# A change to a kernel

A Trainium2 kernel in raw Bass. Each change is traced through the code before it is run; then its result is given, and at the end why.

## The inputs

From the reference program:

~~~python
D_MODEL = 1024
BATCH = 1
SEQ = 256
DEPTH = 2
CONV_WIDTH = 512
CONV_HEADS = 8
CONV_HEAD_DIM = CONV_WIDTH // CONV_HEADS
CONV_K = 3
GMLP_WIDTH = 512
GMLP_HEADS = 4
GMLP_HEAD_DIM = GMLP_WIDTH // GMLP_HEADS
CHUNK = 128
MIX_WIDTH = CONV_WIDTH + GMLP_WIDTH
IN_PROJ_WIDTH = 3 * CONV_WIDTH + 2 * GMLP_WIDTH
D_FF_DENSE = 2816
N_EXPERTS = 8
TOP_K = 2
D_FF_EXPERT = 3584
N_DENSE = (DEPTH + 1) // 2
N_MOE = DEPTH // 2
ALPHA = (2 * DEPTH) ** 0.25
BETA = (8 * DEPTH) ** -0.25
LN_EPS = 1e-5
RMS_EPS = 1e-6
kernel_name = "hybrid_conv_sgu_moe_deepnorm"
_drawn_inputs = setup_inputs
def setup_inputs(seed: int = 0) -> dict:
    key = jax.random.key(seed)
    ks = jax.random.split(key, 24)
    n = jax.random.normal
    f32 = jnp.float32
    return {
        "x": n(ks[0], (BATCH, SEQ, D_MODEL), f32),
        "w_in": n(ks[1], (DEPTH, D_MODEL, IN_PROJ_WIDTH), f32) * D_MODEL ** -0.5,
        "conv_w": n(ks[2], (DEPTH, CONV_K, CONV_WIDTH), f32) * CONV_K ** -0.5,
        "v_g": 1.0 + 0.01 * n(ks[3], (DEPTH, GMLP_WIDTH), f32),
        "v_b": 0.01 * n(ks[4], (DEPTH, GMLP_WIDTH), f32),
        "w_s": n(ks[5], (DEPTH, GMLP_HEADS, CHUNK, CHUNK), f32) * CHUNK ** -0.5,
        "b_s": 1.0 + 0.01 * n(ks[6], (DEPTH, GMLP_HEADS, CHUNK), f32),
        "out_g": 1.0 + 0.01 * n(ks[7], (DEPTH, MIX_WIDTH), f32),
        "w_out": n(ks[8], (DEPTH, MIX_WIDTH, D_MODEL), f32) * (BETA * MIX_WIDTH ** -0.5),
        "ln1_g": 1.0 + 0.01 * n(ks[9], (DEPTH, D_MODEL), f32),
        "ln1_b": 0.01 * n(ks[10], (DEPTH, D_MODEL), f32),
        "ln2_g": 1.0 + 0.01 * n(ks[11], (DEPTH, D_MODEL), f32),
        "ln2_b": 0.01 * n(ks[12], (DEPTH, D_MODEL), f32),
        "w_gate": n(ks[13], (N_DENSE, D_MODEL, D_FF_DENSE), f32) * D_MODEL ** -0.5,
        "w_up": n(ks[14], (N_DENSE, D_MODEL, D_FF_DENSE), f32) * D_MODEL ** -0.5,
        "w_down": n(ks[15], (N_DENSE, D_FF_DENSE, D_MODEL), f32) * (BETA * D_FF_DENSE ** -0.5),
        "w_router": n(ks[16], (N_MOE, D_MODEL, N_EXPERTS), f32) * D_MODEL ** -0.5,
        "we_gate": n(ks[17], (N_MOE, N_EXPERTS, D_MODEL, D_FF_EXPERT), f32) * D_MODEL ** -0.5,
        "we_up": n(ks[18], (N_MOE, N_EXPERTS, D_MODEL, D_FF_EXPERT), f32) * D_MODEL ** -0.5,
        "we_down": n(ks[19], (N_MOE, N_EXPERTS, D_FF_EXPERT, D_MODEL), f32) * (BETA * D_FF_EXPERT ** -0.5),
    }
def setup_inputs(seed=0):
    import zlib
    import numpy as np
    out = dict(_drawn_inputs(seed))
    spreads = {}
    factors = {'v_g': 8.0,
     'v_b': 8.0,
     'b_s': 8.0,
     'out_g': 8.0,
     'ln1_g': 3.076,
     'ln1_b': 2.963,
     'ln2_g': 3.458,
     'ln2_b': 3.134}
    for name, (base, spread) in spreads.items():
        noise = np.random.default_rng([zlib.crc32(name.encode()), seed]).standard_normal(out[name].shape)
        drawn = base * np.exp(spread * noise) if base else spread * noise
        out[name] = __import__('jax').numpy.asarray(drawn.astype(out[name].dtype))
    for name, factor in factors.items():
        out[name] = (out[name] * factor).astype(out[name].dtype)
    return out
~~~

## The kernel

This version passes the check below. Parts that the changes do not touch are left out, as marked.

~~~python
import concourse.bass as bass
from concourse import mybir
from contextlib import ExitStack
P = 128
BANK = 512
DEPTH = 2
# ... lines 7 to 12 stand in the diff
    f32 = mybir.dt.float32
    f32r = mybir.dt.float32r
    i32 = mybir.dt.int32
    ALU = mybir.AluOpType
    ACT = mybir.ActivationFunctionType
    X = mybir.AxisListType.X
    ds = bass.ds
    _, TOK, D = x_in.shape
    NT = TOK // P
    KD = D // P
# ... lines 23 to 27 left out
    E = we_gate.shape[1]
# ... lines 29 to 39 left out
    N_STEPS = E * STEPS
# ... lines 41 to 58 left out
    with ctx:
        def sb(name, shape, dt=f32):
            return ctx.enter_context(nc.sbuf_tensor(name, shape, dt))
        def sem(name):
            return ctx.enter_context(nc.semaphore(name))
        raw = sb("raw", [P, RING, PIECE])
        w_hi = sb("w_hi", [P, PARTS, PIECE], f32r)
        w_lo = sb("w_lo", [P, PARTS, PIECE], f32r)
        x = sb("x", [P, NT, D])
        t_hi = sb("t_hi", [P, KD * TOK], f32r)
        t_lo = sb("t_lo", [P, KD * TOK], f32r)
        a_hi = sb("a_hi", [P, KD * TOK], f32r)
        a_lo = sb("a_lo", [P, KD * TOK], f32r)
        pick = sb("pick", [P, NT, 2, P], f32r)
        ln_rows = sb("ln_rows", [P, 2, D])
        y_work = sb("y_work", [P, KD * TOK])
        ident = sb("ident", [P, P])
        mean_conv = sb("mean_conv", [P, P])
        mean_gmlp = sb("mean_gmlp", [P, P])
        before = sb("before", [P, P], f32r)
        ones = sb("ones", [P, P], f32r)
        N_CHAN = DEPTH * (TAPS * CB + KD) + KD
        chan_rows = sb("chan_rows", [N_CHAN, P])
# ... lines 82 to 88 stand in the diff
        with ExitStack() as mixers:
            def early(name, shape):
                return mixers.enter_context(nc.sbuf_tensor(name, shape, f32))
            work = early("work", [P, 4112])
            v_rows = early("v_rows", [P, 2, GW])
            bs_rows = early("bs_rows", [P, DEPTH, HEADS, P])
            wsT = early("wsT", [P, DEPTH * HEADS, P])
        hT_hi = sb("hT_hi", [P, COL], f32r)
        hT_lo = sb("hT_lo", [P, COL], f32r)
        ys_hi = sb("ys_hi", [P, D], f32r)
        ys_lo = sb("ys_lo", [P, D], f32r)
        pickT = sb("pickT", [P, 2, TOK], f32r)
        third_hi = sb("third_hi", [P, KD, P], f32r)
        third_lo = sb("third_lo", [P, KD, P], f32r)
        v = work[:, 0:1024].rearrange("p (n c) -> p n c", n=NT)
        gmlp_sq = work[:, 0:1024].rearrange("p (c t) -> p c t", c=CB)
        cg = work[:, 1024:2048].rearrange("p (c t) -> p c t", c=CB)
        conv = cg
        q = work[:, 2048:3080].rearrange("p (c t) -> p c t", c=CB)
        conv_sq = work[:, 2048:3072].rearrange("p (c t) -> p c t", c=CB)
        zb = work[:, 3088:4112].rearrange("p (h n t) -> p h n t", h=HEADS, n=NT)
        zb2 = work[:, 3088:4112].rearrange("p (c t) -> p c t", c=CB)
        y = y_work[:, :].rearrange("p (c t) -> p c t", c=KD)
        ws_raw = y_work[:, 0:1024].rearrange("p (l s) -> p l s", s=P)
        silu_buf = y_work[:, 0:1024].rearrange("p (i c t) -> p i c t", i=2, c=2)
        h_buf = y_work[:, 1024:2048].rearrange("p (i c t) -> p i c t", i=2, c=2)
# ... lines 115 to 123 stand in the diff
        xT_hi, xT_lo, y_hi, y_lo = (
            a[:, :].rearrange("p (k t) -> p k t", k=KD) for a in (t_hi, t_lo, a_hi, a_lo))
        x_hi, x_lo = (a[:, :].rearrange("p (n d) -> p n d", n=NT) for a in (t_hi, t_lo))
        xg_hi, xg_lo = ([two[:, 0], two[:, 1], third[:]] for two, third in (
            (a[:, :].rearrange("p (i k t) -> p i k t", i=2, k=KD), third)
# ... lines 129 to 131 left out
        h_hi, h_lo = (a[:, 0:4 * TOK].rearrange("p (i b t) -> p i b t", i=2, b=2) for a in (a_hi, a_lo))
# ... lines 133 to 144 left out
        first_oh = small[:, 48:64].rearrange("p (n e) -> p n e", n=NT)
        second_oh = small[:, 64:80].rearrange("p (n e) -> p n e", n=NT)
        tmp_e = small[:, 80:96].rearrange("p (n e) -> p n e", n=NT)
        combine = small[:, 112:128].rearrange("p (n e) -> p n e", n=NT)
        place = small[:, 128:144]
        slot_of = small[:, 144:162].rearrange("p (n e) -> p n e", n=NT)
# ... lines 151 to 163 left out
        accp = ctx.enter_context(nc.psum_tensor("accp", [P, 4, BANK], f32))
        turn = ctx.enter_context(nc.psum_tensor("turn", [P, 4, BANK], f32))
# ... lines 166 to 171 left out
        slot_filled = [sem(f"slot_filled{i}") for i in range(RING)]
        rows_copied, h_turned = sem("rows_copied"), sem("h_turned")
        vrows_reloaded, ln_reloaded = sem("vrows_reloaded"), sem("ln_reloaded")
        hi_done, split_done, piece_used = sem("hi_done"), sem("split_done"), sem("piece_used")
        x_loaded = [[sem(f"x_loaded{n}{half}") for half in range(2)] for n in range(NT)]
        first_filled = [sem(f"first_filled{c}") for c in range(len(FIRST))]
        first_hi, first_split, v0_done = sem("first_hi"), sem("first_split"), sem("v0_done")
        ws_loaded, chan_loaded, vrows_loaded, bs_loaded, ln_loaded, wr_loaded = (
            sem(n) for n in ("ws_loaded", "chan_loaded", "vrows_loaded", "bs_loaded", "ln_loaded",
                             "wr_loaded"))
        ident_zero, ident_ready, consts_ready, before_ones, ws_masked, mean_conv_ready = (
            sem(n) for n in ("ident_zero", "ident_ready", "consts_ready", "before_ones", "ws_masked",
                             "mean_conv_ready"))
        x_transposed, ws_transposed, chan_transposed = sem("x_transposed"), sem("ws_transposed"), sem("chan_transposed")
        wsT_ready, chan_ready, xT_hi_ready, xT_ready = (
            sem(n) for n in ("wsT_ready", "chan_ready", "xT_hi_ready", "xT_ready"))
        z_done, v_gelu, v_var, v_rstd, v_ready, cg_ready, q_ready, zb_ready, y_conv_raw = (
            sem(n) for n in ("z_done", "v_gelu", "v_var", "v_rstd", "v_ready", "cg_ready", "q_ready", "zb_ready",
                             "y_conv_raw"))
        u_gelu, y_gmlp_raw, conv_squared, gmlp_squared = (
            sem(n) for n in ("u_gelu", "y_gmlp_raw", "conv_squared", "gmlp_squared"))
        conv_mean, gmlp_mean, rms_log, rms_ready, y_normed, y_hi_ready, y_ready = (
# ... lines 194 to 201 stand in the diff
                             "pick_ready", "x_hi_ready", "x_lo_ready"))
        gathered, xg_hi_ready, xg_lo_ready, xg_piece, xg_copied = (
            sem(n) for n in ("gathered", "xg_hi_ready", "xg_lo_ready", "xg_piece", "xg_copied"))
        slots_written, slots_read = sem("slots_written"), sem("slots_read")
        e_silu, e_h, e_hT, e_hT_hi, e_hT_lo, ys_hi_ready, ys_ready, scattered, acc_added = (
            sem(n) for n in ("e_silu", "e_h", "e_hT", "e_hT_hi", "e_hT_lo", "ys_hi_ready", "ys_ready", "scattered",
                             "acc_added"))
        over_loaded, over_hi, over_split, over_used, over_pick, over_gathered, over_xg = (
            sem(n) for n in ("over_loaded", "over_hi", "over_split", "over_used", "over_pick", "over_gathered",
                             "over_xg"))
        over_silu, over_h, over_hT, over_hT_hi, over_hT_lo, over_ys_hi, over_ys, over_scattered, over_added = (
            sem(n) for n in ("over_silu", "over_h", "over_hT", "over_hT_hi", "over_hT_lo", "over_ys_hi", "over_ys",
                             "over_scattered", "over_added"))
        half_summed, last_ys_hi, last_ys = sem("half_summed"), sem("last_ys_hi"), sem("last_ys")
        row_mean, row_squares, out_scaled, out_ready = (
            sem(n) for n in ("row_mean", "row_squares", "out_scaled", "out_ready"))
        over_sums = sem("over_sums")
        out_written, dve_step = sem("out_written"), sem("dve_step")
# ... lines 220 to 225 left out
        def transposed(build, n, half=1):
            return 2 * (NT * build + n) + half + 1
# ... lines 228 to 234 left out
        def gather_at(e, s, place):
            if e % 2 and e < E - 1 and (s, place) in PAIR:
                return e + 1, PAIR[s, place]
# ... lines 238 to 241 left out
        def _(sp):
# ... lines 243 to 271 left out
            def load_x(n):
                for half in range(2):
                    cols = slice(half * BANK, (half + 1) * BANK)
# ... lines 275 to 307 left out
            for i, (n, cols) in enumerate(((0, slice(0, D)), (1, slice(0, BANK)), (1, slice(BANK, D)))):
# ... lines 309 to 312 left out
        def _(pool):
            nc.gpsimd.memset(ident[:], 0.0).then_inc(ident_zero, 1)
            pool.wait_ge(ident_zero, 1)
            nc.gpsimd.affine_select(out=ident[:], in_=ident[:], compare_op=ALU.not_equal, fill=1.0, base=0,
                                    pattern=[[-1, P]], channel_multiplier=1).then_inc(ident_ready, 1)
# ... lines 318 to 333 stand in the diff
            def power(var_sem, rstd_sem, at, n):
                pool.wait_ge(var_sem, n)
                nc.gpsimd.tensor_tensor(rstd[:, at:at + 1], var_eps[:, at:at + 1], neg_half,
                                        ALU.pow).then_inc(rstd_sem, 1)
# ... lines 338 to 343 left out
            for l in range(DEPTH):
                for n in range(NT):
                    power(v_var, v_rstd, n, NT * l + n + 1)
                if l == 0:
                    pool.wait_ge(v_ready, NT)
# ... lines 349 to 354 stand in the diff
            for n in range(NT):
                power(ln_var, ln_rstd, 2 + n, 3 * NT + n + 1)
        @block.scalar
        def _(act):
# ... lines 359 to 375 left out
            def round_xT(build, n, half, source):
                nc.scalar.copy(xT_hi[:, 4 * half:4 * half + 4, n * P:(n + 1) * P], source).then_inc(xT_hi_ready, 1)
            def round_tile(build, n):
                for half in range(2):
                    act.wait_ge(x_transposed, transposed(build, n, half))
                    round_xT(build, n, half, turn[:, 2 * n + half, :].rearrange("p (k t) -> p k t", t=P))
            def first_parts(p):
                for c, (piece, k0, k1) in enumerate(FIRST):
                    if piece == p:
                        act.wait_ge(first_filled[c], 16)
                        part = slice(k0 * HALF, k1 * HALF)
# ... lines 387 to 391 left out
            for l in range(DEPTH):
# ... lines 393 to 424 left out
                if l == 0:
                    act.wait_ge(consts_ready, 1)
# ... lines 427 to 497 left out
            def round_last_h():
                act.wait_ge(e_hT, N_STEPS)
                for half in range(2):
# ... lines 501 to 503 left out
                    cols = slice(half * HALF, (half + 1) * HALF)
# ... lines 505 to 511 left out
            def copy_tokens(e, j):
                act.wait_ge(xg_piece, copied(e - 1) + j + 1)
                ks = slice(2 * (j % 4), 2 * (j % 4) + 2)
# ... lines 515 to 518 left out
            def tokens_at(e, s, place):
                at = gather_at(e, s, place)
# ... lines 521 to 550 left out
            def finish_rounding():
                for c in range(2):
                    cols = slice(c * BANK, (c + 1) * BANK)
# ... lines 554 to 559 left out
            def overflow(e):
# ... lines 561 to 574 left out
                nc.scalar.copy(pickT[:, 0, :], accp[:, 3, 0:TOK]).then_inc(over_xg, 1)
# ... lines 576 to 590 left out
            fullest = act.value_load(most_i[0:1, 0:1], min_val=0, max_val=TOK)
# ... lines 592 to 594 left out
            with act.Else():
                finish_rounding()
                act.wait_ge(*split_of(MOE_AT + MOE_PIECES - 1))
                act.wait_ge(acc_added, added(E))
                with act.Fori(0, E) as e:
# ... lines 600 to 602 left out
        def _(dve):
            steps = [0]
            def step(ins):
                steps[0] += 1
                ins.then_inc(dve_step, 1)
                dve.wait_ge(dve_step, steps[0])
            def rest_of(out, whole, hi):
                return nc.vector.tensor_tensor(out, whole, hi.bitcast(f32), ALU.subtract)
            def split_lo(p):
                dve.wait_ge(hi_done, p - 1)
                rest_of(w_lo[:, p % PARTS, :], raw[:, p % RING, :], w_hi[:, p % PARTS, :]).then_inc(split_done, 1)
            def splits(first, last):
                for p in range(first, last + 1):
                    split_lo(p)
            def used(p):
                dve.wait_ge(piece_used, upto(p))
            def rest_of_xT(build, n, half, source):
                dve.wait_ge(xT_hi_ready, transposed(build, n, half))
                at = slice(n * P, (n + 1) * P)
                rest_of(xT_lo[:, 4 * half:4 * half + 4, at], source,
                        xT_hi[:, 4 * half:4 * half + 4, at]).then_inc(xT_ready, 1)
            def rest_of_tile(build, n):
                for half in range(2):
                    rest_of_xT(build, n, half, turn[:, 2 * n + half, :].rearrange("p (k t) -> p k t", t=P))
            def statistics(rows_ap, n, at, width, eps, var_sem):
                for i in range(width // 512):
                    last = nc.vector.bn_stats(stats[:, 6 * i:6 * i + 6], rows_ap[:, i * 512:(i + 1) * 512])
                step(last)
                variance(n, at, width // 512, eps, var_sem)
            def variance(n, at, parts, eps, var_sem):
                step(nc.vector.bn_aggr(mv[n], stats[:, 0:6 * parts]))
                nc.vector.tensor_scalar_add(var_eps[:, at:at + 1], mv[n][:, 1:2], eps).then_inc(var_sem, 1)
            def layer_norm(number, last_piece, between=None):
                def sums(n, half):
# ... lines 637 to 642 left out
                    cols = slice(half * BANK, (half + 1) * BANK)
                    step(nc.vector.scalar_tensor_tensor(out=x[:, n, cols], in0=x[:, n, cols], scalar=ALPHA,
                                                        in1=accp[:, 2 * n + half, :], op0=ALU.mult, op1=ALU.add))
                    return nc.vector.bn_stats(stats[:, 6 * half:6 * half + 6], x[:, n, cols])
                def normalise(n):
                    variance(n, 2 + n, 2, LN_EPS, ln_var)
                    for half in range(2):
                        cols = slice(half * BANK, (half + 1) * BANK)
                        last = nc.vector.scalar_tensor_tensor(out=x[:, n, cols], in0=x[:, n, cols],
                                                              scalar=mv[n][:, 0:1], in1=ln_rows[:, 0, cols],
                                                              op0=ALU.subtract, op1=ALU.mult)
                    step(last)
                    dve.wait_ge(ln_rstd, NT * number + n + 1)
                    for half in range(2):
                        cols = slice(half * BANK, (half + 1) * BANK)
                        nc.vector.scalar_tensor_tensor(out=x[:, n, cols], in0=x[:, n, cols],
                                                       scalar=rstd[:, 2 + n:3 + n], in1=ln_rows[:, 1, cols],
                                                       op0=ALU.mult, op1=ALU.add).then_inc(ln_norm, 1)
                build = number + 1
                dve.wait_ge(*((ln_reloaded, 32 * number) if number else (ln_loaded, 32)))
                sums(0, 0)
                step(sums(0, 1))
# ... lines 665 to 668 left out
                rest_of_tile(build, 0)
                step(sums(1, 1))
                normalise(1)
                rest_of_tile(build, 1)
            def negative_mean(n):
                nc.vector.tensor_scalar(neg_mean[:, n:n + 1], row_sums[:, 2 * n:2 * n + 1],
                                        row_sums[:, 2 * n + 1:2 * n + 2], -1.0 / D, ALU.add, ALU.mult).then_inc(row_mean, 1)
            def router_sum(n, half):
# ... lines 677 to 681 left out
                cols = slice(half * BANK, (half + 1) * BANK)
                step(nc.vector.scalar_tensor_tensor(out=x[:, n, cols], in0=x[:, n, cols], scalar=ALPHA,
                                                    in1=accp[:, 2 * n + half, :], op0=ALU.mult, op1=ALU.add,
                                                    accum_out=row_sums[:, 2 * n + half:2 * n + half + 1]))
            def centre(n):
                negative_mean(n)
                dve.wait_ge(row_mean, n + 1)
                for half in range(2):
                    cols = slice(half * BANK, (half + 1) * BANK)
                    nc.vector.scalar_tensor_tensor(out=centred[:, n, cols], in0=x[:, n, cols],
                                                   scalar=neg_mean[:, n:n + 1], in1=ln_rows[:, 0, cols],
                                                   op0=ALU.add, op1=ALU.mult).then_inc(centred_ready, 1)
            def finish_tile(n):
                dve.wait_ge(centred_ready, 2 * n + 2)
                dve.wait_ge(ln_rstd, NT * 2 + n + 1)
                nc.vector.scalar_tensor_tensor(out=x[:, n, :], in0=centred[:, n, :], scalar=rstd[:, 2 + n:3 + n],
                                               in1=ln_rows[:, 1, :], op0=ALU.mult, op1=ALU.add).then_inc(ln_norm, 2)
            def choose(e):
                for n in range(NT):
                    last = nc.vector.tensor_scalar(pick[:, n, e % 2, :], slot_iota[:, 0:P], slot_of[:, n, e:e + 1],
                                                   None, ALU.is_equal)
                last.then_inc(pick_ready, 1)
            step(nc.vector.memset(mean_conv[:], 0.0))
# ... lines 705 to 708 left out
            def first_part(c):
                p, k0, k1 = FIRST[c]
                dve.wait_ge(first_hi, c + 1)
                part = slice(k0 * HALF, k1 * HALF)
# ... lines 713 to 715 left out
                first_part(half)
            first_part(2)
            first_part(3)
            rest_of_tile(0, 1)
# ... lines 720 to 729 stand in the diff
                dve.wait_ge(vrows_reloaded if l else vrows_loaded, 32)
# ... lines 731 to 742 stand in the diff
                    dve.wait_ge(ws_transposed, 1)
                    nc.vector.tensor_copy(wsT[:], accp[:, 2:4, :].rearrange("p b (l s) -> p (b l) s",
                                                                           s=P)).then_inc(wsT_ready, 1)
                for i in range(2):
                    split_lo(at + 6 + i)
                    dve.wait_ge(cg_ready, 2 * l + i + 1)
                    used(at + 4 + i)
                    nc.vector.tensor_tensor(q[:, 2 * i:2 * i + 2, 2:], turn_half[:, 2 * i:2 * i + 2, :],
                                            cg[:, 2 * i:2 * i + 2, :], ALU.mult).then_inc(q_ready, 1)
                split_lo(at + 8)
# ... lines 753 to 755 left out
                for c in range(CB):
                    last = nc.vector.tensor_scalar(conv[:, c, :], q[:, c, 0:TOK], tap_col(l, 0, c), None, ALU.mult)
                step(last)
                for k in range(1, TAPS):
                    for c in range(CB):
                        last = nc.vector.scalar_tensor_tensor(out=conv[:, c, :], in0=q[:, c, k:k + TOK],
                                                              scalar=tap_col(l, k, c), in1=conv[:, c, :],
                                                              op0=ALU.mult, op1=ALU.add)
                    step(last)
                split_lo(at + 9)
                for i in range(2):
                    used(at + 6 + i)
                    nc.vector.tensor_tensor(y[:, 2 * i:2 * i + 2, :], turn_half[:, 4 + 2 * i:6 + 2 * i, :],
                                            conv[:, 2 * i:2 * i + 2, :], ALU.mult).then_inc(y_conv_raw, 1)
                splits(at + 10, at + 12)
                def over_rms(group, buf):
                    c0 = CB * group
                    for i in range(2):
                        dve.wait_ge(rms_ready, 4 * l + 2 * group + i + 1)
                        for c in (2 * i, 2 * i + 1):
                            last = nc.vector.scalar_tensor_tensor(out=y[:, c0 + c, :], in0=y[:, c0 + c, :],
                                                                  scalar=out_g_col(l, c0 + c), in1=buf[:, c, :],
                                                                  op0=ALU.mult, op1=ALU.mult)
# ... lines 779 to 785 left out
                for i in range(2):
                    for n in range(NT):
                        last = nc.vector.tensor_tensor(zb[:, 2 * i:2 * i + 2, n, :],
                                                       acc_half[:, CB + 2 * i:CB + 2 * i + 2, n * P:(n + 1) * P],
                                                       bs_rows[:, l, 2 * i:2 * i + 2, :], ALU.add)
# ... lines 791 to 796 left out
                for i in range(2):
                    dve.wait_ge(u_gelu, 2 * l + i + 1)
                    nc.vector.tensor_tensor(y[:, CB + 2 * i:CB + 2 * i + 2, :], y[:, CB + 2 * i:CB + 2 * i + 2, :],
                                            zb2[:, 2 * i:2 * i + 2, :], ALU.mult).then_inc(y_gmlp_raw, 1)
                split_lo(at + 13)
                dve.wait_ge(y_gmlp_raw, 2 * l + 2)
                over_rms(1, zb2)
                rest_of_y(1, 0)
                split_lo(at + 14)
                rest_of_y(1, 1)
                split_lo(at + 15)
# ... lines 808 to 813 stand in the diff
                    nc.vector.tensor_reduce(bias_part, bias_terms.rearrange("p k e -> p e k"), X,
                                            ALU.add).then_inc(bias_summed, 1)
                    for j in range(GROUPS):
                        p = DENSE_AT + 3 * j + 3
                        if j:
                            split_lo(p)
                        up = accp[:, 0:2, HALF:BANK] if j == 0 else turn_half[:, 4 * (j % 2) + 2:4 * (j % 2) + 4, :]
                        dve.wait_ge(silu_ready, j + 1)
                        used(dense_up(j))
                        nc.vector.tensor_tensor(h_buf[:, j % 2], up, silu_buf[:, j % 2], ALU.mult).then_inc(h_whole, 1)
                        if j < GROUPS - 1:
                            split_lo(p + 1)
                        if j == 0:
                            dve.wait_ge(bias_spread, 1)
                            nc.vector.tensor_copy(router_bias, accp[:, 3, 0:E]).then_inc(bias_ready, 1)
# ... lines 829 to 831 left out
                        if j < GROUPS - 1:
                            split_lo(p + 2)
                    layer_norm(1, MIX1_AT - 1, lambda: split_lo(MIX1_AT + 1))
# ... lines 835 to 847 left out
            def low_rows(n, cols):
                dve.wait_ge(x_hi_ready, n + 1)
                rest_of(x_lo[:, n, cols], x[:, n, cols], x_hi[:, n, cols]).then_inc(x_lo_ready, 1)
            def bcast(a):
                return a.unsqueeze(2).to_broadcast([P, NT, E])
            for n in range(NT):
                dve.wait_ge(logits_done, n + 1)
                last = nc.vector.scalar_tensor_tensor(out=logits[:, n, :], in0=accp[:, n, 0:E],
                                                      scalar=rstd[:, 2 + n:3 + n], in1=router_bias,
                                                      op0=ALU.mult, op1=ALU.add)
# ... lines 858 to 888 stand in the diff
                                      pairs_lo[:, 2 * b:2 * b + 2]).then_inc(xg_lo_ready, 1)
            step(nc.vector.tensor_tensor(tmp_e, second_oh, first_oh, ALU.subtract))
            step(nc.vector.tensor_tensor(tmp_e, tmp_e, logits, ALU.mult))
            nc.vector.tensor_reduce(gap, tmp_e, X, ALU.add).then_inc(gap_ready, 1)
            splits(MOE_AT + 2, MOE_AT + 3)
            dve.wait_ge(gap_exp, 1)
            step(nc.vector.tensor_scalar_add(den, exp_gap, 1.0))
            step(nc.vector.reciprocal(g_first, den))
            step(nc.vector.tensor_tensor(g_second, exp_gap, g_first, ALU.mult))
            nc.vector.tensor_tensor(combine, first_oh, bcast(g_first), ALU.mult)
            step(nc.vector.tensor_tensor(tmp_e, second_oh, bcast(g_second), ALU.mult))
            step(nc.vector.tensor_tensor(combine, combine, tmp_e, ALU.add))
            def times_up(i):
                dve.wait_ge(e_silu, i + 1)
                used(step_at(i) + 3)
                nc.vector.tensor_tensor(h_e[:, i % 2, :], turn[:, 2 * (i % 2) + 1, :], silu_e[:, i % 2, :],
                                        ALU.mult).then_inc(e_h, 1)
# ... lines 906 to 908 left out
            def rest_of_last_h():
                for half in range(2):
                    dve.wait_ge(e_hT_hi, N_STEPS + half)
                    cols = slice(half * HALF, (half + 1) * HALF)
# ... lines 913 to 916 left out
            def accumulate(e, j, bank):
                n, half = SCATTER[j]
                cols = slice(half * BANK, (half + 1) * BANK)
                dve.wait_ge(acc_added, added(e))
                dve.wait_ge(scattered, 4 * e + j + 1)
                nc.vector.scalar_tensor_tensor(out=x[:, n, cols], in0=bank, scalar=combine[:, n, e:e + 1],
                                               in1=x[:, n, cols], op0=ALU.mult, op1=ALU.add).then_inc(acc_added, 1)
            def after_up(i):
# ... lines 925 to 927 left out
                if s == STEPS - 1 and e % 2 == 0 and e < E - 2:
# ... lines 929 to 937 left out
            for i in range(N_STEPS):
# ... lines 939 to 945 left out
                else:
                    split_lo(b + 4)
                times_up(i)
                after_up(i)
            split_lo(MOE_AT + MOE_PIECES - 1)
            rest_of_last_h()
            def finish_experts(means):
                dve.wait_ge(acc_added, added(E - 1))
                for c in range(2):
                    cols = slice(c * BANK, (c + 1) * BANK)
                    dve.wait_ge(last_ys_hi, c + 1)
                    rest_of(ys_lo[:, cols], accp[:, c, :], ys_hi[:, cols]).then_inc(last_ys, 1)
                    for n in range(NT):
                        dve.wait_ge(scattered, 4 * (E - 1) + 2 * c + n + 1)
                        nc.vector.scalar_tensor_tensor(out=x[:, n, cols], in0=turn[:, 2 * n + c, :],
                                                       scalar=combine[:, n, E - 1:E], in1=x[:, n, cols],
                                                       op0=ALU.mult, op1=ALU.add,
                                                       accum_out=row_sums[:, 2 * n + c:2 * n + c + 1]).then_inc(
                                                           acc_added, 1)
                        if c and means:
                            dve.wait_ge(acc_added, added(E - 1, 3 + n))
                            negative_mean(n)
            def finish_rows():
                dve.wait_ge(ln_reloaded, 32 * 3)
                dve.wait_ge(e_hT, N_STEPS)
                for n in range(NT):
                    dve.wait_ge(row_mean, NT + n + 1)
                    nc.vector.scalar_tensor_tensor(out=centred[:, n, :], in0=x[:, n, :], scalar=neg_mean[:, n:n + 1],
                                                   in1=ln_rows[:, 0, :], op0=ALU.add, op1=ALU.mult).then_inc(out_scaled, 1)
                for n, cols in ((0, slice(0, D)), (1, slice(0, BANK)), (1, slice(BANK, D))):
                    dve.wait_ge(out_scaled, n + 1)
                    dve.wait_ge(ln_rstd, NT * 3 + n + 1)
                    nc.vector.scalar_tensor_tensor(out=x[:, n, cols], in0=centred[:, n, cols],
                                                   scalar=rstd[:, 2 + n:3 + n], in1=ln_rows[:, 1, cols],
                                                   op0=ALU.mult, op1=ALU.add).then_inc(out_ready, 1)
            def overflow(e):
                for n in range(NT):
                    last = nc.vector.tensor_scalar(pick[:, n, 0, :], slot_iota[:, P:TOK], slot_of[:, n, ds(e, 1)], None,
                                                   ALU.is_equal)
# ... lines 985 to 988 left out
                for s in range(STEPS):
# ... lines 990 to 993 left out
                    nc.vector.tensor_tensor(h_e[:, 0, :], turn[:, 1, :], silu_e[:, 0, :], ALU.mult).then_inc(over_h, 1)
# ... lines 995 to 1000 left out
                for j, (n, half) in enumerate(SCATTER):
                    cols = slice(half * BANK, (half + 1) * BANK)
                    dve.wait_ge(over_scattered, e * 4 + (j + 1))
                    nc.vector.scalar_tensor_tensor(out=x[:, n, cols], in0=turn[:, j, :],
                                                   scalar=combine[:, n, ds(e, 1)], in1=x[:, n, cols], op0=ALU.mult,
                                                   op1=ALU.add).then_inc(over_added, 1)
                dve.wait_ge(over_added, e * 4 + 4)
            dve.wait_ge(counts_ready, 1)
            fullest = dve.value_load(most_i[0:1, 0:1], min_val=0, max_val=TOK)
# ... lines 1010 to 1012 left out
            with dve.Else():
                finish_experts(False)
                dve.wait_ge(acc_added, added(E))
                with dve.Fori(0, E) as e:
                    overflow(e)
                for n in range(NT):
                    for c in range(2):
                        nc.vector.tensor_reduce(row_sums[:, 2 * n + c:2 * n + c + 1],
                                                x[:, n, c * BANK:(c + 1) * BANK], X, ALU.add).then_inc(over_sums, 1)
# ... lines 1022 to 1025 left out
        def _(pe):
# ... lines 1027 to 1038 left out
            def transpose_x(build, n):
                for half in range(2):
                    if build == 0:
                        pe.wait_ge(x_loaded[n][half], 16)
                    elif build < 3:
                        pe.wait_ge(ln_norm, transposed(build - 1, n, half))
                    else:
                        pe.wait_ge(centred_ready, 2 * n + half + 1)
                    rows = centred if build == 3 else x
                    for k in range(4):
# ... lines 1049 to 1054 stand in the diff
                for k in range(KD):
                    if k in (0, KD // 2):
                        pe.wait_ge(xT_hi_ready, transposed(build, n, 2 * k // KD))
                    nc.tensor.matmul(to, xT_hi[:, k, tile], wh[:, k, :], start=(k == 0), stop=False)
                    nc.tensor.matmul(to, xT_hi[:, k, tile], wl[:, k, :], start=False, stop=False)
                for k in range(KD):
                    if k in (0, KD // 2):
                        pe.wait_ge(xT_ready, transposed(build, n, 2 * k // KD))
                    last = nc.tensor.matmul(to, xT_lo[:, k, tile], wh[:, k, :], start=False, stop=(k == KD - 1))
                return last
            def first_columns(p, n, to, before_last=None):
                tile = slice(n * P, (n + 1) * P)
# ... lines 1067 to 1085 left out
            def two_blocks(p, to):
                wh, wl = split_columns(p)
                for b in range(2):
                    at = slice(b * P, (b + 1) * P)
# ... lines 1090 to 1093 left out
            def keep_clock(count, bank):
                for _ in range(count):
                    nc.tensor.matmul(turn[:, bank, :], a_hi[:, 0:P], a_hi[:, 0:BANK], start=True, stop=True)
            def rows_product(n, half, wd, left, first, last_one):
                cols = slice(half * BANK, (half + 1) * BANK)
# ... lines 1099 to 1110 left out
            def last_rows(pieces, build):
                for n in range(NT):
                    for i, (p, left, ready) in enumerate(pieces):
# ... lines 1114 to 1116 left out
                        for half in range(2):
                            if n and i and half:
                                transpose_x(build, 0)
# ... lines 1120 to 1139 left out
            for l in range(DEPTH):
# ... lines 1141 to 1169 left out
                if l == 0:
                    pe.wait_ge(consts_ready, 1)
# ... lines 1172 to 1185 left out
                def gmlp_means():
                    for b in range(2):
                        pe.wait_ge(gmlp_squared, 2 * l + b + 1)
                        nc.tensor.matmul(turn[:, 2 + b, :], mean_gmlp[:], gmlp_sq[:, 2 * b:2 * b + 2, :].rearrange(
# ... lines 1190 to 1208 left out
                for j in range(1, GROUPS):
                    for i, p in enumerate((dense_gate(j), dense_up(j))):
                        two_blocks(p, turn_half[:, 4 * (j % 2) + 2 * i:4 * (j % 2) + 2 * i + 2, :])
                        if j == 1 and i == 0:
# ... lines 1213 to 1219 left out
                            pe.wait_ge(consts_rounded, 1)
                            pe.wait_ge(bias_summed, 1)
                            nc.tensor.matmul(accp[:, 3, 0:E], ones[:].bitcast(f32), bias_part, start=True,
                                             stop=True).then_inc(bias_spread, 1)
                    if j == 1:
                        pe.wait_ge(bias_ready, 1)
# ... lines 1226 to 1231 left out
            for n in range(NT):
                if n:
                    transpose_x(3, 1)
                for k in range(KD):
                    if k == 0 and n:
                        pe.wait_ge(rows_copied_dve, 1)
                    elif k in (0, KD // 2):
                        pe.wait_ge(rows_copied, 2 * k // KD + 1 if n == 0 else 3)
# ... lines 1240 to 1253 stand in the diff
                        last = nc.tensor.matmul(to[:, k - k0], part[:, n, k * P:(k + 1) * P], pick[:, n, which],
                                                start=(n == 0), stop=(n == NT - 1))
                return last
            def transpose_pick(i):
                for n in range(NT):
                    last = nc.tensor.transpose(accp[:, 3, i * TOK + n * P:i * TOK + (n + 1) * P],
                                               pick[:, n, i, :].bitcast(f32), ident[:])
# ... lines 1261 to 1271 left out
            def half_down(half, w, first, last_one):
                wh, wl = [a.rearrange("p (j d) -> p j d", j=2) for a in w]
                for j in range(2):
                    at = (2 * half + j) * P
                    for c in range(2):
                        cols = slice(c * BANK, (c + 1) * BANK)
# ... lines 1278 to 1280 left out
            def scatter(e, j, to):
                n, half = SCATTER[j]
                cols = slice(half * BANK, (half + 1) * BANK)
# ... lines 1284 to 1302 left out
            def last_down():
                first = step_down(N_STEPS - 1)
                for c in range(2):
                    cols = slice(c * BANK, (c + 1) * BANK)
                    for j in range(4):
# ... lines 1308 to 1312 left out
                        at = slice(j * P, (j + 1) * P)
# ... lines 1314 to 1316 left out
            def last_scatter(c):
                pe.wait_ge(last_ys, c + 1)
                for n in range(NT):
                    j = SCATTER.index((n, c))
                    scatter(E - 1, j, turn[:, j, :]).then_inc(scattered, 1)
            def scatter_piece(e, j):
                pe.wait_ge(ys_ready, e + 1)
                pe.wait_ge(acc_added, added(e, j))
                pe.wait_ge(xg_copied, copied(e + 1) + (1 if e + 1 < E - 1 and e % 2 == 0 else 0))
                scatter(e, j, accp[:, 3, :]).then_inc(scattered, 1)
            def gather_piece(e, j):
# ... lines 1328 to 1333 left out
                gather((x_hi, x_lo)[j // 4], misc_pair, k0, k0 + 2, slice(0, 2)).then_inc(xg_piece, 1)
            def gather_piece_at(e, s, place):
                at = gather_at(e, s, place)
# ... lines 1337 to 1369 left out
            def gather_first(part, to, ready):
                for n in range(NT):
                    for k in range(KD):
                        ready(n, k)
                        last = nc.tensor.matmul(to[:, k], part[:, n, k * P:(k + 1) * P], pick[:, n, :],
# ... lines 1375 to 1377 left out
            def hi_there(n, k):
                if k == 0:
                    pe.wait_ge(pick_ready, n + 1)
                    pe.wait_ge(x_hi_ready, n + 1)
# ... lines 1382 to 1387 stand in the diff
            gather_first(x_lo, pairs_lo, lo_there)
            for i in range(N_STEPS + 1):
                if i == 0:
                    first_gate()
# ... lines 1392 to 1430 left out
            fullest = pe.value_load(most_i[0:1, 0:1], min_val=0, max_val=TOK)
            with pe.If(fullest > P):
                pe.wait_ge(acc_added, added(E))
                with pe.Fori(0, E) as e:
# ... lines 1435 to 1452 left out
~~~

## The check

Each version is built for the chip and then run in the instruction-level simulator with its race detector on. The run must end, and the outputs must be finite and agree with the reference within bounds. A version can fail by a data race, a semaphore race, a deadlock, NaN or inf, wrong values, a read of memory that it has not written, or a refusal by the build. The simulator fills memory that was never written with NaN and refuses most reads of bytes that still belong to an earlier tile.

## Change 1, to the kernel above

~~~diff
--- before.py
+++ after.py
@@ -7,6 +7,7 @@
 ALPHA = (2 * DEPTH) ** 0.25
 LN_EPS = 1e-5
 RMS_EPS = 1e-6
+TINY = 2.0 ** -126
 TOP_K = 2
 def hybrid_trunk_kernel(nc, x_in, w_in, conv_w, v_g, v_b, w_s, b_s, out_g, w_out, ln1_g, ln1_b, ln2_g, ln2_b,
                         w_gate, w_up, w_down, w_router, we_gate, we_up, we_down, out):
@@ -82,7 +83,7 @@
         chan = sb("chan", [P, 64])
         wr = sb("wr", [P, KD, E])
         slot_iota = sb("slot_iota", [P, TOK])
-        lower = sb("lower", [P, E, E])
+        margin = sb("margin", [P, E, E])
         mask = sb("mask", [P, NT, E], f32r)
         small = sb("small", [P, 208])
         most_i = sb("most_i", [1, 96], i32)
@@ -115,9 +116,9 @@
         silu_e = y_work[:, 0:1024].rearrange("p (i f) -> p i f", i=2)
         h_e = y_work[:, 1024:2048].rearrange("p (i f) -> p i f", i=2)
         xT = work[:, 0:2048].rearrange("p (k t) -> p k t", k=KD)
-        versus = work[:, 2048:2304].rearrange("p (n e i f) -> p n e i f", n=NT, e=E, i=2)
-        bias_terms = work[:, 2048:2112].rearrange("p (k e) -> p k e", k=KD)
-        bias_part = work[:, 2112:2120]
+        versus = work[:, 2048:2176].rearrange("p (n e f) -> p n e f", n=NT, e=E)
+        bias_terms = work[:, 2176:2240].rearrange("p (k e) -> p k e", k=KD)
+        bias_part = work[:, 2240:2248]
         squared = work[:, 3088:4112]
         before_whole, ones_whole = work[:, 3088:3216], work[:, 3216:3344]
         centred = y_work[:, :].rearrange("p (n d) -> p n d", n=NT)
@@ -194,8 +195,8 @@
             sem(n) for n in ("conv_mean", "gmlp_mean", "rms_log", "rms_ready", "y_normed", "y_hi_ready", "y_ready"))
         sum_done, ln_var, ln_rstd, ln_norm = (sem(n) for n in ("sum_done", "ln_var", "ln_rstd", "ln_norm"))
         centred_ready, rows_copied_dve = sem("centred_ready"), sem("rows_copied_dve")
-        consts_rounded, bias_summed, bias_spread, bias_ready = (
-            sem(n) for n in ("consts_rounded", "bias_summed", "bias_spread", "bias_ready"))
+        router_consts, consts_rounded, bias_summed, bias_spread, bias_ready, pos_kept = (
+            sem(n) for n in ("router_consts", "consts_rounded", "bias_summed", "bias_spread", "bias_ready", "pos_kept"))
         silu_ready, h_whole, h_hi_ready, h_ready = (sem(n) for n in ("silu_ready", "h_whole", "h_hi_ready", "h_ready"))
         logits_done, gap_ready, gap_exp, mask_ready, pos_done, counts_ready, pick_ready, x_hi_ready, x_lo_ready = (
             sem(n) for n in ("logits_done", "gap_ready", "gap_exp", "mask_ready", "pos_done", "counts_ready",
@@ -318,16 +319,17 @@
             nc.gpsimd.memset(neg_half, -0.5)
             nc.gpsimd.memset(eps_rms, RMS_EPS)
             nc.gpsimd.memset(eps_ln, LN_EPS)
-            nc.gpsimd.memset(mean_gmlp[:], 1.0 / P)
-            nc.gpsimd.memset(before_whole, 1.0)
-            nc.gpsimd.memset(ones_whole, 1.0)
-            nc.gpsimd.iota(slot_iota[:], pattern=[[1, TOK]], base=1000, channel_multiplier=0,
-                           allow_small_or_imprecise_dtypes=True)
-            nc.gpsimd.iota(lower[:], pattern=[[1, E], [-1, E]], base=0, channel_multiplier=0,
-                           allow_small_or_imprecise_dtypes=True).then_inc(before_ones, 1)
-            pool.wait_ge(before_ones, 1)
-            nc.gpsimd.affine_select(out=before_whole, in_=before_whole, compare_op=ALU.is_gt, fill=0.0, base=0,
-                                    pattern=[[1, P]], channel_multiplier=-1).then_inc(consts_ready, 1)
+            nc.gpsimd.memset(mean_gmlp[:], 1.0 / P).then_inc(consts_ready, 1)
+            def router_constants():
+                nc.gpsimd.memset(before_whole, 1.0)
+                nc.gpsimd.memset(ones_whole, 1.0)
+                nc.gpsimd.iota(slot_iota[:], pattern=[[1, TOK]], base=0, channel_multiplier=0,
+                               allow_small_or_imprecise_dtypes=True)
+                nc.gpsimd.iota(margin[:], pattern=[[-1, E], [1, E]], base=0, channel_multiplier=0,
+                               allow_small_or_imprecise_dtypes=True).then_inc(before_ones, 1)
+                pool.wait_ge(before_ones, 1)
+                nc.gpsimd.affine_select(out=before_whole, in_=before_whole, compare_op=ALU.is_gt, fill=0.0, base=0,
+                                        pattern=[[1, P]], channel_multiplier=-1).then_inc(router_consts, 1)
             pool.wait_ge(ws_loaded, 16)
             nc.gpsimd.affine_select(out=ws_raw, in_=ws_raw, compare_op=ALU.is_ge, fill=0.0, base=0,
                                     pattern=[[0, DEPTH * HEADS], [-1, P]], channel_multiplier=1).then_inc(ws_masked, 1)
@@ -349,6 +351,7 @@
                     for i, a in enumerate((v_g, v_b)):
                         pool.dma_start(v_rows[:, i, :], a[1].partition_broadcast(P)).then_inc(vrows_reloaded, 16)
                     layer_norm(0, (ln2_g[0], ln2_b[0]))
+                    router_constants()
                     layer_norm(1, (ln1_g[1], ln1_b[1]))
                 else:
                     layer_norm(2, (ln2_g[1], ln2_b[1]))
@@ -720,10 +723,6 @@
             first_part(4)
             first_part(5)
             splits(2, 3)
-            dve.wait_ge(consts_ready, 1)
-            nc.vector.tensor_copy(before[:], before_whole)
-            nc.vector.tensor_copy(ones[:], ones_whole).then_inc(consts_rounded, 1)
-            nc.vector.tensor_scalar(lower[:], lower[:], 0.0, None, ALU.is_gt)
             for l in range(DEPTH):
                 at = l * MIX1_AT
                 nc.vector.memset(q[:, :, 0:TAPS - 1], 0.0)
@@ -731,12 +730,12 @@
                 for n in range(NT):
                     dve.wait_ge(v_gelu, NT * l + n + 1)
                     statistics(v[:, n, :], n, n, GW, LN_EPS, v_var)
+                    split_lo(at + 4 + n)
                     dve.wait_ge(v_rstd, NT * l + n + 1)
                     step(nc.vector.tensor_scalar(v[:, n, :], v[:, n, :], mv[n][:, 0:1], rstd[:, n:n + 1],
                                                  ALU.subtract, ALU.mult))
                     step(nc.vector.tensor_tensor(v[:, n, :], v[:, n, :], v_rows[:, 0, :], ALU.mult))
                     nc.vector.tensor_tensor(v[:, n, :], v[:, n, :], v_rows[:, 1, :], ALU.add).then_inc(v_ready, 1)
-                    split_lo(at + 4 + n)
                 if l == 0:
                     dve.wait_ge(chan_transposed, 1)
                     nc.vector.tensor_copy(chan[:, 0:N_CHAN], accp[:, 1, 0:N_CHAN]).then_inc(chan_ready, 1)
@@ -808,6 +807,10 @@
                 if l == 0:
                     layer_norm(0, at + 13)
                     splits(DENSE_AT + 2, DENSE_AT + 3)
+                    dve.wait_ge(router_consts, 1)
+                    nc.vector.tensor_copy(before[:], before_whole)
+                    nc.vector.tensor_copy(ones[:], ones_whole).then_inc(consts_rounded, 1)
+                    nc.vector.tensor_scalar(margin[:], margin[:], 0.0, TINY, ALU.is_gt, ALU.mult)
                     dve.wait_ge(wr_loaded, 16)
                     step(nc.vector.tensor_tensor(bias_terms, wr[:], chan[:, O_B:O_B + KD].unsqueeze(2).to_broadcast(
                         [P, KD, E]), ALU.mult))
@@ -858,31 +861,32 @@
             step(last)
             others = logits.unsqueeze(2).to_broadcast([P, NT, E, E])
             own = logits.unsqueeze(3).to_broadcast([P, NT, E, E])
-            nc.vector.tensor_tensor(versus[:, :, :, 0, :], others, own, ALU.is_gt)
-            step(nc.vector.tensor_tensor(versus[:, :, :, 1, :], others, own, ALU.is_equal))
-            step(nc.vector.tensor_tensor(versus[:, :, :, 1, :], versus[:, :, :, 1, :],
-                                         lower[:].unsqueeze(1).to_broadcast([P, NT, E, E]), ALU.mult))
-            step(nc.vector.tensor_reduce(place, versus.rearrange("p n e i f -> p (n e) (i f)"), X, ALU.add))
+            step(nc.vector.tensor_tensor(versus, others, own, ALU.subtract))
+            step(nc.vector.tensor_tensor(versus, versus, margin[:].unsqueeze(1).to_broadcast([P, NT, E, E]), ALU.is_ge))
+            step(nc.vector.tensor_reduce(place, versus.rearrange("p n e f -> p (n e) f"), X, ALU.add))
             placed = place.rearrange("p (n e) -> p n e", n=NT)
-            nc.vector.tensor_scalar(mask[:], placed, 1.5, None, ALU.is_lt).then_inc(mask_ready, 1)
-            nc.vector.tensor_scalar(first_oh, placed, 0.0, None, ALU.is_equal)
-            step(nc.vector.tensor_scalar(second_oh, placed, 1.0, None, ALU.is_equal))
+            nc.vector.tensor_scalar(mask[:], placed, 2.5, None, ALU.is_lt).then_inc(mask_ready, 1)
+            nc.vector.tensor_scalar(first_oh, placed, 1.0, None, ALU.is_equal)
+            step(nc.vector.tensor_scalar(second_oh, placed, 2.0, None, ALU.is_equal))
             dve.wait_ge(pos_done, 1)
             dve.wait_ge(mask_ready, 1)
-            step(nc.vector.scalar_tensor_tensor(out=slot_of[:, :, 0:E],
-                                                in0=accp[:, 2, 0:NT * E].rearrange("p (n e) -> p n e", n=NT),
-                                                scalar=1000.0, in1=mask[:].bitcast(f32), op0=ALU.add, op1=ALU.mult))
+            chosen = mask[:].bitcast(f32)
+            pos = accp[:, 2, 0:NT * E].rearrange("p (n e) -> p n e", n=NT)
             for n in range(NT):
                 for e in range(2):
-                    last = nc.vector.tensor_scalar(pick[:, n, e, :], slot_iota[:, 0:P], slot_of[:, n, e:e + 1], None,
-                                                   ALU.is_equal)
+                    last = nc.vector.tensor_scalar(pick[:, n, e, :], slot_iota[:, 0:P], pos[:, n, e:e + 1],
+                                                   chosen[:, n, e:e + 1], ALU.is_equal, ALU.mult)
                 last.then_inc(pick_ready, 1)
+            nc.vector.scalar_tensor_tensor(out=slot_of[:, :, 0:E], in0=pos, scalar=1000.0, in1=chosen, op0=ALU.add,
+                                           op1=ALU.mult).then_inc(pos_kept, 1)
             low_rows(0, slice(0, D))
-            low_rows(1, slice(0, BANK))
             dve.wait_ge(pos_done, 2)
             step(nc.vector.tensor_reduce(most[0:1, :], accp[0:1, 3, 0:E], X, ALU.max))
             nc.vector.tensor_copy(most_i[0:1, 0:1], most[0:1, :]).then_inc(counts_ready, 1)
+            low_rows(1, slice(0, BANK))
             low_rows(1, slice(BANK, D))
+            dve.wait_ge(pos_kept, 1)
+            step(nc.vector.tensor_scalar_add(slot_of[:, :, 0:E], slot_of[:, :, 0:E], -1000.0))
             for b in range(4):
                 dve.wait_ge(gathered, 4 + b + 1)
                 nc.vector.tensor_copy(first_lo_tokens[:, 2 * b:2 * b + 2],
@@ -1049,6 +1053,8 @@
                         cols = slice((4 * half + k) * P, (4 * half + k + 1) * P)
                         last = nc.tensor.transpose(turn[:, 2 * n + half, k * P:(k + 1) * P], rows[:, n, cols], ident[:])
                     last.then_inc(x_transposed, 1)
+                    if build == 3 and n:
+                        keep_clock(1, 0)
             def tile_columns(p, build, n, to):
                 wh, wl = split_columns(p)
                 tile = slice(n * P, (n + 1) * P)
@@ -1240,14 +1246,14 @@
                     last = nc.tensor.matmul(accp[:, n, 0:E], xT[:, k, n * P:(n + 1) * P], wr[:, k, :],
                                             start=(k == 0), stop=(k == KD - 1))
                 last.then_inc(logits_done, 1)
-            keep_clock(6, 0)
+            keep_clock(5, 0)
             pe.wait_ge(mask_ready, 1)
             nc.tensor.matmul(accp[:, 2, 0:E], before[:], mask[:, 0, :], start=True, stop=True)
             nc.tensor.matmul(accp[:, 2, E:2 * E], before[:], mask[:, 1, :], start=True, stop=False)
             nc.tensor.matmul(accp[:, 2, E:2 * E], ones[:], mask[:, 0, :], start=False, stop=True).then_inc(pos_done, 1)
             nc.tensor.matmul(accp[:, 3, 0:E], ones[:], mask[:, 0, :], start=True, stop=False)
             nc.tensor.matmul(accp[:, 3, 0:E], ones[:], mask[:, 1, :], start=False, stop=True).then_inc(pos_done, 1)
-            keep_clock(3, 0)
+            keep_clock(2, 0)
             def gather(part, to, k0, k1, which):
                 for k in range(k0, k1):
                     for n in range(NT):
@@ -1382,6 +1388,8 @@
             def lo_there(n, k):
                 if k == 0 or (n and k == KD // 2):
                     pe.wait_ge(x_lo_ready, n + 1 + (1 if k else 0))
+                if n == 0 and k == 4:
+                    pe.wait_ge(pos_kept, 1)
                 if n == 0 and k == KD - 2:
                     pe.wait_ge(counts_ready, 1)
             gather_first(x_hi, pairs_hi, hi_there)
~~~

### Trace

1. Hunks, in order.
 - `TINY = 2**-126` is added.
 - `lower` becomes `margin` at the same size.
 - `versus` shrinks to `work[2048:2176]`. `bias_terms` moves to 2176:2240 and `bias_part` to 2240:2248.
 - Semaphores `router_consts` and `pos_kept` are added.
 - Pool: `consts_ready` moves to the `mean_gmlp` memset. The router constants become a function called after `layer_norm(0, ...)`. The `slot_iota` base drops from 1000 to 0.
 - DVE: the conversion of `before`, `ones` and `margin` moves into `l == 0` after `layer_norm(0)`. `split_lo(at + 4 + n)` moves ahead of the `v_rstd` wait.
 - DVE router: new ranking, picks made straight from PSUM `pos`, `slot_of` finished later, `low_rows(1, first half)` after the counts.
 - PE: `keep_clock(1, 0)` in `transpose_x`, counts 6→5 and 3→2, and a `pos_kept` wait in `lo_there`.

2. `work` overlays. `bias_terms` ends at 2240, where `bias_part` begins, and both lie in `q`'s range 2048:3080, as before. Could layer 1's `q` overwrite `bias_part` before PE reads it? DVE executes `dve.wait_ge(bias_spread, 1)` in the dense loop, ahead of layer 1's `q` writes, and `bias_spread` is incremented by the matmul that reads `bias_part`. `versus` is written after layer 1 and no longer overlaps the bias buffers at all.

3. `before_whole`/`ones_whole` occupy 3088:3344, inside `zb`/`zb2` at 3088:4112. Pool now writes them in mid-kernel; could layer 0's `zb2` still be in use? Its last printed reader is `over_rms(1, zb2)` on DVE. DVE then enters `layer_norm(0, ...)`, takes several `step` waits and increments `ln_var`. Pool's body at lines 338 to 343 is left out, but DVE waits `ln_rstd` there, so Pool must answer `ln_var` before `router_constants()`. ACT's writes to that buffer precede `rms_ready`, which DVE waited on. The overwrite is ordered.

4. Readers of the constants. Pool's `affine_select` increments `router_consts`, and DVE waits for it before reading `before_whole`, `ones_whole` and `margin`. The memsets and iotas come earlier on the Pool queue. The Trainium skill states that queue is FIFO and that each core runs its own share in sequence, so completion of the last instruction on all cores covers the earlier ones. `slot_iota` is first printed as read long after that wait. Layer 1's `zb` write is on DVE, after the copies and many steps.

5. Is there a cycle? DVE finishes `layer_norm(0)`, then waits `router_consts`. Pool reaches it after `layer_norm(0, ...)`, which needs only layer-norm 0 progress, and ahead of `layer_norm(1, ...)`. PE's `consts_rounded` wait is in the j=1 dense step, and DVE increments it before `bias_terms`. No cycle appears.

6. The removed DVE wait on `consts_ready`: which reads did it cover? The printed ones are `before_whole`, `ones_whole`, `lower` and later `slot_iota`, all now behind `router_consts`. ACT and PE still wait `consts_ready`. The eps memsets and `mean_gmlp` precede or carry that increment, so those operands are covered.

7. Moved split. For n=0 it runs `split_lo(at+4)` and for n=1 `split_lo(at+5)`, each now before that tile's `v_ready`. Could ACT's rounding of piece at+5 need `v_ready`? ACT's lines are left out. In layer 0 the old order already ran split 5 before `wsT_ready`, so the rounding cannot depend on token mixing, which needs `wsT`. A separate dependence on `v_ready` is not shown. `mv[n]` came from a stepped `bn_aggr`, so the interposed instruction does not disturb it.

8. Ranking. `margin[e,f]` starts as f−e, then becomes TINY for f>e and 0 otherwise. `others − own` is logit_f − logit_e.
 - For f<e, `>= 0` counts greater or equal.
 - For f=e, 0≥0 counts the expert itself.
 - For f>e, `>= TINY` counts strictly greater, save for differences below 2^-126.

 Places therefore start at 1. The best expert has 1 and the second 2, matching thresholds 2.5, 1.0 and 2.0. The old rule gave ties to the lower index, and so does this. Each step in the chain waits on `dve_step`. Shapes are [P,2,8,8]=128 columns, equal to the new slice.

9. First picks. `(slot_iota == pos) * chosen` uses iota 0..127 and the exclusive prefix count. A token not chosen gives 0. Are two pointer scalars legal here, one in PSUM and one in SBUF? The Trainium skill on VectorE asks only for one shared dtype; `accp` is f32 and `chosen` is bitcast to f32. Its PSUM page says pointer scalars do not count against the single PSUM tensor input, which implies a PSUM scalar is accepted. All operands start at partition 0.

10. `slot_of`. First it is (pos+1000)·mask with `pos_kept` incremented; after a `pos_kept` wait, −1000 is added in a step. Chosen tokens hold pos, others −1000, never equal to iota 0..255. `choose(e)` for later experts and `overflow` (iota 128..255) run after that step. The new base agrees.

11. PSUM bank 2 reuse. `pos` is in `accp` bank 2. The definition of `pairs_lo` is left out, but the guard `k == KD - 2` on `counts_ready` (bank 3) fits eight 256-word blocks over `accp`: k=4,5 fall in bank 2 and k=6,7 in bank 3. Could the gather overwrite `pos` while DVE reads it? `if n == 0 and k == 4: pe.wait_ge(pos_kept, 1)` follows both picks and the `slot_of` read. PE's counts matmuls meanwhile use bank 3.

12. Semaphore order. `x_lo_ready` still goes 1 (tile 0), 2, 3 (tile 1 halves); PE waits 1, 2, 3. `counts_ready` now comes before the second increment, and PE needs it at n=0, k=6, before n=1. `pos_done` 2 precedes the gather on PE. `pos_kept` has one increment, so no wait can be met by a different one.

13. New `keep_clock(1, 0)`. By indentation it sits inside the half loop, so it runs twice for build 3, tile 1, writing `turn` bank 0. Tile 0's transposes used banks 0 and 1. Are they still being read? In the n=0 router pass PE waited `rows_copied` 1 at k=0 and 2 at k=4, before `transpose_x(3, 1)`. Tile 1 uses banks 2 and 3. `a_hi` holds rounded data and the printed lines show no writer in that window. The later helper definition is harmless, as the call comes after it.

14. Forecast. No fault was followed to failure. The riskiest new access is DVE's prolonged reading of `pos` in bank 2, closed by PE's `pos_kept` wait at k=4; next is the PSUM pointer scalar beside an SBUF one, where the fp32 bitcast meets the dtype rule. A residual doubt lies in the unseen ACT order behind the moved split. The version is expected to pass.

Verdict before the run: it passes the check (chance of passing: 84 in 100).

### Result

The version failed with a data race.

~~~text
RaceCondition: Single-core race (core 0)
READ(small) without proper synchronization with prior op WRITE(small) which is Pool instruction #8, but this READ is only synchronized with Pool instructions through #7.
Prior Instruction I-869 :  PL Memset out=[dt.float32@small_set+25:[[208, 128], [1, 1]]] mode=Const constant=3204448256 
Current Instruction I-876 :  PL TensorTensor wait:S[v_var]>=1 out=[dt.float32@small_set+20:[[208, 128], [1, 1]]] in=[dt.float32@small_set+16:[[208, 128], [1, 1]], dt.float32@small_set+25:[[208, 128], [1, 1]]] op=AluOpType.pow  update:S[v_rstd]++1
~~~

## Trying a fix

The message names Pool's own memory: memset #8 writes `small` column 25 with bits 3204448256, which is -0.5, so it is `nc.gpsimd.memset(neg_half, -0.5)`. The read is the `ALU.pow` in `power(v_var, v_rstd, ...)`, which waits only for `v_var` >= 1 and is ordered after Pool instructions through #7. Before the change, `pool.wait_ge(before_ones, 1)` stood between them; its iota came after the memset, so it ordered the later read. Change 1 moved that wait into `router_constants()`, which is called after the first `power` calls. DVE's `v_var` increment proves nothing about Pool's memset. A repair needs a Pool wait on an increment that follows the memset. `consts_ready`, now on the `mean_gmlp` memset, is one and covers every `power` call. The other printed readers of Pool's constants have waits: `consts_ready` on ACT and PE, `router_consts` on DVE.

~~~diff
--- before.py
+++ after.py
@@ -321,4 +321,5 @@
             nc.gpsimd.memset(eps_ln, LN_EPS)
             nc.gpsimd.memset(mean_gmlp[:], 1.0 / P).then_inc(consts_ready, 1)
+            pool.wait_ge(consts_ready, 1)
             def router_constants():
                 nc.gpsimd.memset(before_whole, 1.0)
~~~

Pool now waits for the memset that follows `neg_half`, so all later `pow` reads are ordered as the old `before_ones` wait ordered them. The awaited increment comes from the preceding Pool instruction and needs no other engine, so no cycle or changed count arises. The remaining risk is a second fault that this early stop hid: the late writes to `before_whole` over `zb`, the moved `split_lo`, or the PSUM picks. The trace found orderings for most of these. Chance of passing: 86 in 100.

The patched version passed the check.

The run confirms that one Pool wait on `consts_ready` cures the reported race, though it was not run on a chip. The cause overlooks `ident` in "`consts_ready` on ACT and PE, `router_consts` on DVE": PE's printed transposes read it, and their waits stand in left-out lines. The try says that a repair needs a Pool wait, which is too narrow: DVE's wait on `consts_ready`, put back ahead of its first `v_var` increment, would also order the read. The Pool wait could also stand directly before Pool's layer loop. No run tested another hunk alone.

## Why change 1 failed

The deciding rule is the checker's, from the message: program order on Pool does not order a write before a later read. Two waits protected the read before: Pool's on `before_ones`, and DVE's on `consts_ready`, deleted by the change, which reached `power` through `v_var`.

By the Trainium skill's GPSIMD page, a core starts an instruction after finishing its share of the previous one, and the stated hazard is a read of another core's partitions. Both operands start at partition 0 and cover the same 128 partitions, so each core reads its own write. Only the checker objects on that reading, and the patch then only quiets the check: it does not change the value that the chip would read from `neg_half`.

The trace in hindsight. Step 6 failed. It asked what the removed DVE wait on `consts_ready` covered, listed `before_whole`, `ones_whole`, `lower` and `slot_iota`, and concluded that the eps and `mean_gmlp` operands were covered too. `neg_half` was missing, for the step asked only about reads by DVE, ACT and PE.

No step treated `pool.wait_ge(before_ones, 1)` as a moved wait. Step 4 followed only `router_consts` and the constants that moved. Its rule, that waiting for a later Pool instruction covers the earlier ones, is not at fault: the patched version rests on the same rule.

The printed code shows the gap: the `neg_half` memset carries no increment, and `power` waits only on `var_sem`. Any link had to come through a wait on a later Pool increment, and the remaining `consts_ready` waits on ACT and PE did not bring one to this read.

The ranking, bank and `pos_kept` steps named no fault, and the patched version keeps those lines and passes.

To carry over. When a wait is moved or deleted along with some Pool setup, list every earlier Pool write it also covered, such as constants read later by Pool itself. Find another semaphore path to each reader, since this race detector does not take Pool program order alone as ordering a Pool write before a later Pool read.
